# Completion semaphores for the activation-tile loads in the two-sequence hybrid RG-LRU / short-conv / conv-FFN trunk kernel

A Trainium2 kernel in raw Bass for eight cores, reviewed for correctness before it was run.

## The reference

~~~python
import math
import jax, jax.numpy as jnp
from jax import lax
import numpy as np
D_MODEL = 1024
BATCH = 16
SEQ = 2048
DEPTH = 4
CHUNK = 64
D_MIX = D_MODEL
LRU_HEADS = 8
LRU_WIDTH = D_MIX // 2
LRU_HEAD_DIM = LRU_WIDTH // LRU_HEADS
SC_GROUPS = 8
SC_WIDTH = D_MIX - LRU_WIDTH
SC_GROUP_DIM = SC_WIDTH // SC_GROUPS
LRU_CONV = 4
SC_CONV = 3
MLP_CONV = 3
D_FF = 3 * D_MODEL
LRU_C = 8.0
IN_COLS = 2 * LRU_WIDTH + 3 * SC_WIDTH
EPS = 1e-6
kernel_name = "hybrid_rglru_shortconv_convffn_trunk"
def rms_norm(x, g):
    xf = x.astype(jnp.float32)
    y = xf * lax.rsqrt(jnp.mean(xf * xf, axis=-1, keepdims=True) + EPS)
    return (y * g.astype(jnp.float32)).astype(x.dtype)
def causal_dwconv(x, w, b=None):
    k_width = w.shape[0]
    s = x.shape[1]
    xp = jnp.pad(x, ((0, 0), (k_width - 1, 0), (0, 0)))
    y = xp[:, 0:s] * w[0]
    for k in range(1, k_width):
        y = y + xp[:, k:k + s] * w[k]
    if b is not None:
        y = y + b
    return y
def block_diag_linear(x, w, b):
    bsz, s, _ = x.shape
    h, dh, _ = w.shape
    xh = x.reshape(bsz, s, h, dh)
    y = jnp.einsum('bshd,hde->bshe', xh, w) + b
    return y.reshape(bsz, s, h * dh)
def linear_scan(a, b):
    def combine(left, right):
        a_l, b_l = left
        a_r, b_r = right
        return a_l * a_r, a_r * b_l + b_r
    _, h = lax.associative_scan(combine, (a, b), axis=1)
    return h
def rg_lru(x, w_a, b_a, w_x, b_x, lam):
    xf = x.astype(jnp.float32)
    r = jax.nn.sigmoid(block_diag_linear(xf, w_a.astype(jnp.float32), b_a.astype(jnp.float32)))
    i = jax.nn.sigmoid(block_diag_linear(xf, w_x.astype(jnp.float32), b_x.astype(jnp.float32)))
    log_a = -LRU_C * r * jax.nn.softplus(-lam.astype(jnp.float32))
    a = jnp.exp(log_a)
    mult = jnp.sqrt(jnp.clip(-jnp.expm1(2.0 * log_a), 0.0, None))
    h = linear_scan(a, mult * (i * xf))
    return h.astype(x.dtype)
def setup_inputs(seed: int = 0) -> dict:
    key = jax.random.key(seed)
    ks = jax.random.split(key, 24)
    f32 = jnp.float32
    def nrm(k, shape, fan_in):
        return jax.random.normal(k, shape, f32) * (fan_in ** -0.5)
    def gain(k, shape):
        return 1.0 + 0.05 * jax.random.normal(k, shape, f32)
    def bias(k, shape):
        return 0.01 * jax.random.normal(k, shape, f32)
    u = jax.random.uniform(ks[7], (DEPTH, LRU_WIDTH), f32, 0.9, 0.999)
    s = u ** (1.0 / LRU_C)
    lam = jnp.log(s) - jnp.log1p(-s)
    return {
        "x": jax.random.normal(ks[0], (BATCH, SEQ, D_MODEL), f32),
        "norm1_g": gain(ks[1], (DEPTH, D_MODEL)),
        "w_in": nrm(ks[2], (DEPTH, D_MODEL, IN_COLS), D_MODEL),
        "lru_conv_w": nrm(ks[3], (DEPTH, LRU_CONV, LRU_WIDTH), LRU_CONV),
        "lru_conv_b": bias(ks[4], (DEPTH, LRU_WIDTH)),
        "lru_w_a": nrm(ks[5], (DEPTH, LRU_HEADS, LRU_HEAD_DIM, LRU_HEAD_DIM), LRU_HEAD_DIM),
        "lru_b_a": bias(ks[6], (DEPTH, LRU_HEADS, LRU_HEAD_DIM)),
        "lru_w_x": nrm(ks[8], (DEPTH, LRU_HEADS, LRU_HEAD_DIM, LRU_HEAD_DIM), LRU_HEAD_DIM),
        "lru_b_x": bias(ks[9], (DEPTH, LRU_HEADS, LRU_HEAD_DIM)),
        "lru_lambda": lam,
        "sc_conv_w": nrm(ks[10], (DEPTH, SC_CONV, SC_WIDTH), SC_CONV),
        "lru_out_g": gain(ks[11], (DEPTH, LRU_WIDTH)),
        "sc_out_g": gain(ks[12], (DEPTH, SC_WIDTH)),
        "w_out": nrm(ks[13], (DEPTH, D_MIX, D_MODEL), D_MIX),
        "norm2_g": gain(ks[14], (DEPTH, D_MODEL)),
        "mlp_w_up": nrm(ks[15], (DEPTH, D_MODEL, D_FF), D_MODEL),
        "mlp_w_gate": nrm(ks[16], (DEPTH, D_MODEL, D_FF), D_MODEL),
        "mlp_conv_w": nrm(ks[17], (DEPTH, MLP_CONV, D_FF), MLP_CONV),
        "mlp_conv_b": bias(ks[18], (DEPTH, D_FF)),
        "mlp_w_down": nrm(ks[19], (DEPTH, D_FF, D_MODEL), D_FF),
        "final_g": gain(ks[20], (D_MODEL,)),
    }
def reference(x, norm1_g, w_in, lru_conv_w, lru_conv_b, lru_w_a, lru_b_a, lru_w_x, lru_b_x,
              lru_lambda, sc_conv_w, lru_out_g, sc_out_g, w_out, norm2_g, mlp_w_up, mlp_w_gate,
              mlp_conv_w, mlp_conv_b, mlp_w_down, final_g):
    h = x
    for l in range(DEPTH):
        u = rms_norm(h, norm1_g[l])
        proj = jnp.einsum('bsd,dc->bsc', u, w_in[l])
        o = 0
        lru_x = proj[..., o:o + LRU_WIDTH]; o += LRU_WIDTH
        lru_gate = proj[..., o:o + LRU_WIDTH]; o += LRU_WIDTH
        sc_b = proj[..., o:o + SC_WIDTH]; o += SC_WIDTH
        sc_c = proj[..., o:o + SC_WIDTH]; o += SC_WIDTH
        sc_v = proj[..., o:o + SC_WIDTH]
        xa = causal_dwconv(lru_x, lru_conv_w[l], lru_conv_b[l])
        ya = rg_lru(xa, lru_w_a[l], lru_b_a[l], lru_w_x[l], lru_b_x[l], lru_lambda[l])
        ya = ya * jax.nn.gelu(lru_gate, approximate=True)
        yb = sc_b * causal_dwconv(sc_c * sc_v, sc_conv_w[l])
        y = jnp.concatenate([rms_norm(ya, lru_out_g[l]), rms_norm(yb, sc_out_g[l])], axis=-1)
        h = h + jnp.einsum('bsc,cd->bsd', y, w_out[l])
        v = rms_norm(h, norm2_g[l])
        up = jnp.einsum('bsd,df->bsf', v, mlp_w_up[l])
        gate = jnp.einsum('bsd,df->bsf', v, mlp_w_gate[l])
        act = jax.nn.gelu(causal_dwconv(up, mlp_conv_w[l], mlp_conv_b[l]), approximate=True) * gate
        h = h + jnp.einsum('bsf,fd->bsd', act, mlp_w_down[l])
    return rms_norm(h, final_g)
~~~

## The kernel before

This version failed with a semaphore race:

~~~text
SemaphoreRace: Activation (I-12758) waits for semaphore $107 c_x0 >= 224, which can be met by SP (I-12713) (incremented it to 144), SP (I-12717) (incremented it to 160), SP (I-12721) (incremented it to 176), SP (I-12737) (incremented it to 192), SP (I-12741) (incremented it to 208), SP (I-12754) (incremented it to 224) and also by SP (I-12721) (incremented it to 176), SP (I-12737) (incremented it to 192), SP (I-12741) (incremented it to 208), SP (I-12754) (incremented it to 224), SP (I-12762) (incremented it to 240), SP (I-12768) (incremented it to 256): on hardware the wait may pass after either.
~~~

~~~python
import numpy as np
from contextlib import ExitStack
import concourse.bass as bass
import concourse.mybir as mybir
from concourse.bass_utils import run_bass_kernel_spmd
F32 = mybir.dt.float32
BF16 = mybir.dt.bfloat16
AF = mybir.ActivationFunctionType
ALU = mybir.AluOpType
D = 1024
S = 2048
L = 4
NCORES = 8
SPC = 2
N = 512
NTS = S // N
KC = D // 128
NF = 24
EPS = 1e-6
SLOT = 1024
PIECE = 4 * SLOT
NPA = 7
NPM = 18
P_G1, P_CW, P_CB, P_BA, P_BX, P_LAM, P_SW, P_GA, P_GB, P_G2, P_MW, P_MB, P_FG = (
    0, 8, 24, 28, 32, 36, 40, 52, 56, 60, 68, 140, 164)
P_MD, P_M1, P_LD, P_L1, P_L2, P_SD, P_S1, NPV = 172, 220, 244, 256, 264, 268, 276, 280
SET_G = "gelu_apprx_tanh_and_others"
SET_E = "natural_log_exp_and_others"
class Eng:
    def __init__(self, name, h, sem, is_dma=False):
        self.name, self.h, self.sem, self.is_dma = name, h, sem, is_dma
        self.count = 0
        self.known = {}
        self.snaps = {}
class Buf:
    __slots__ = ("name", "w", "r", "ap")
    def __init__(self, name, ap=None):
        self.name = name
        self.ap = ap
        self.w = None
        self.r = {}
class Sched:
    def _deps(self, reads, writes):
        deps = {}
        def add(e, t):
            if e.is_dma:
                t = e.count
            if t > deps.get(e, 0):
                deps[e] = t
        for b in reads:
            if b.w is not None:
                add(*b.w)
        for b in writes:
            if b.w is not None:
                add(*b.w)
            for e, t in b.r.items():
                add(e, t)
        return deps
    def _wait(self, eng, deps):
        order = sorted(deps.items(), key=lambda it: it[0].is_dma)
        for e, t in order:
            if e is eng and eng.name == "pe":
                continue
            if t > eng.known.get(e, 0):
                eng.h.wait_ge(e.sem, t)
                self._learn(eng, e, t)
    def _learn(self, eng, e, t):
        known = eng.known
        if t > known.get(e, 0):
            known[e] = t
        for x, u in e.snaps.get(t, {}).items():
            if u > known.get(x, 0):
                known[x] = u
    def _mark(self, eng, tk, reads, writes):
        for b in reads:
            if tk > b.r.get(eng, 0):
                b.r[eng] = tk
        for b in writes:
            b.w = (eng, tk)
            b.r = {}
    def op(self, eng, reads, writes, fn):
        self._wait(eng, self._deps(reads, writes))
        ins = fn()
        eng.count += 1
        ins.then_inc(eng.sem, 1)
        eng.snaps[eng.count] = {x: u for x, u in eng.known.items() if x is not eng}
        self._mark(eng, eng.count, reads, writes)
    def dma(self, q, chan, reads, writes, fn):
        self._wait(q, self._deps(reads, writes))
        ins = fn()
        chan.count += 16
        ins.then_inc(chan.sem, 16)
        chan.snaps[chan.count] = {x: u for x, u in q.known.items() if x is not chan}
        self._mark(chan, chan.count, reads, writes)
class Pool:
    def __init__(self, name, bufs):
        self.name, self.bufs = name, bufs
        self.at = [0.0] * len(bufs)
        self.free = [True] * len(bufs)
    def best(self):
        i = None
        for k, f in enumerate(self.free):
            if f and (i is None or self.at[k] < self.at[i]):
                i = k
        return i
class Val:
    __slots__ = ("pool", "slot", "buf", "last_w", "since", "left", "end")
    def __init__(self, pool=None, buf=None):
        self.pool, self.buf = pool, buf
        self.slot = None
        self.last_w = None
        self.since = []
        self.left = 0
        self.end = 0.0
    @property
    def ap(self):
        return self.buf.ap
class Task:
    __slots__ = ("eng", "occ", "lat", "uses", "outs", "fn", "aset", "lane", "seq", "npred", "succ", "ready",
                 "start", "xfer", "tail")
class Graph:
    def __init__(self):
        self.tasks = []
    def add(self, eng, cost, uses, outs, fn, aset=None, lane=0, xfer=0.0, after=(), behind=None):
        t = Task()
        t.eng, (t.occ, t.lat) = eng, cost
        t.uses, t.outs, t.fn, t.aset, t.lane = uses, outs, fn, aset, lane
        t.seq = len(self.tasks)
        t.succ, t.npred, t.ready, t.xfer, t.tail = [], 0, 0.0, xfer, []
        if behind is not None:
            behind.tail.append(t)
            t.npred += 1
        preds = {}
        for v in uses:
            if v.last_w is not None:
                preds[v.last_w.seq] = v.last_w
        for v in outs:
            if v.last_w is not None:
                preds[v.last_w.seq] = v.last_w
            for r in v.since:
                preds[r.seq] = r
        for p in after:
            preds[p.seq] = p
        preds.pop(t.seq, None)
        for p in preds.values():
            p.succ.append(t)
            t.npred += 1
        for v in uses:
            v.since.append(t)
        for v in outs:
            v.last_w = t
            v.since = []
        for v in set(uses) | set(outs):
            v.left += 1
        self.tasks.append(t)
        return t
TABLE = 1.3
HOLD = 6.0
MARGIN = {0: 0.4, 1: 0.25}
def arrange(graph):
    engines = ("pe", "act", "dve", "pool", "sp")
    ready = {e: [] for e in engines}
    free = {e: 0.0 for e in engines}
    busy = {e: 0.0 for e in engines}
    wire = [0.0]
    current = [None]
    order = []
    for t in graph.tasks:
        if t.npred == 0:
            ready[t.eng].append(t)
    def begin(t):
        at = t.ready
        if t.eng == "pe":
            at += MARGIN[t.lane]
        for v in t.outs:
            if v.pool is not None and v.slot is None:
                i = v.pool.best()
                if i is None:
                    return None
                if v.pool.at[i] > at:
                    at = v.pool.at[i]
        return at
    def choose(e):
        f = free[e]
        cands = []
        for t in ready[e]:
            at = begin(t)
            if at is not None:
                cands.append((max(at, f), t, at))
        if not cands:
            return None
        if e in ("sp", "pool"):
            return min(cands, key=lambda c: (c[0], c[1].seq))[:2]
        lo = min(c[0] for c in cands)
        near = [c for c in cands if c[0] <= lo + 0.02]
        if e == "act":
            same = [c for c in near if c[1].aset is None or c[1].aset == current[0]]
            off = [c for c in near if not (c[1].aset is None or c[1].aset == current[0])]
            late = [c for c in off if lo - c[2] > HOLD]
            if late:
                near = late
            elif same:
                near = same
        c = min(near, key=lambda c: (c[1].lane, c[1].seq) if e == "pe" else (c[1].lane, c[1].seq))
        return c[:2]
    picks = {e: choose(e) for e in engines}
    left = len(graph.tasks)
    while left:
        best = None
        for e in engines:
            c = picks[e]
            if c is not None and (best is None or c[0] < best[0]):
                best = c
        assert best is not None, "stuck"
        at, t = best
        e = t.eng
        if t.aset is not None and t.aset != current[0]:
            order.append(t.aset)
            current[0] = t.aset
            at += TABLE
            busy[e] += TABLE
        touched = {e}
        for v in t.outs:
            if v.pool is not None and v.slot is None:
                v.slot = v.pool.best()
                v.pool.free[v.slot] = False
                v.buf = v.pool.bufs[v.slot]
                touched.update(engines)
        t.start = at
        free[e] = at + t.occ
        busy[e] += t.occ
        end = at + t.lat
        if t.xfer:
            go = max(end, wire[0])
            wire[0] = go + t.xfer
            end = wire[0] + 2.0
        order.append(t)
        ready[e].remove(t)
        left -= 1
        for v in set(t.uses) | set(t.outs):
            v.left -= 1
            if end > v.end:
                v.end = end
            if v.left == 0 and v.pool is not None:
                v.pool.at[v.slot] = v.end
                v.pool.free[v.slot] = True
                touched.update(engines)
        for s in t.succ:
            r = at + t.occ if (s.eng == "pe" and e == "pe") else end
            if r > s.ready:
                s.ready = r
            s.npred -= 1
            if s.npred == 0:
                ready[s.eng].append(s)
                touched.add(s.eng)
        for s in t.tail:
            if at > s.ready:
                s.ready = at
            s.npred -= 1
            if s.npred == 0:
                ready[s.eng].append(s)
                touched.add(s.eng)
        for x in touched:
            picks[x] = choose(x)
    graph.span = max(free.values())
    graph.busy = busy
    return order
C_MM = 0.2165
A_PS, A_PSB, A_PSS, A_SB, A_SBB, A_TINY = (0.50, 0.68), (0.59, 0.77), (0.68, 0.86), (0.54, 0.72), (0.71, 0.89), (0.18, 0.34)
V_TT, V_ST, V_SCAN, V_TINY = (0.61, 0.78), (0.67, 0.84), (1.20, 1.38), (0.11, 0.26)
def build_nc():
    nc = bass.Bass("TRN2", target_bir_lowering=False)
    es = ExitStack()
    def dram(name, shape, dt=F32, kind="ExternalInput"):
        return nc.dram_tensor(name, shape, dt, kind=kind).ap()
    xT = dram("xT", [SPC, D, S])
    pvec = dram("pvec", [128, L, NPV])
    bdw = dram("bdw", [128, L * 1024])
    w_a = dram("w_a", [L, NPA, 128, PIECE])
    w_m = dram("w_m", [L, NPM, 128, PIECE])
    yT = dram("yT", [SPC, D, S], kind="ExternalOutput")
    ca = dram("ca", [L, NPA, 128, PIECE], BF16, "Internal")
    cm = dram("cm", [L, NPM, 128, PIECE], BF16, "Internal")
    def sb(name, shape, dt=F32):
        return es.enter_context(nc.sbuf_tensor(name, shape, dt))
    def sem(name):
        return es.enter_context(nc.semaphore(name))
    eng = {
        "pe": Eng("pe", nc.tensor, sem("s_pe")),
        "act": Eng("act", nc.scalar, sem("s_act")),
        "dve": Eng("dve", nc.vector, sem("s_dve")),
        "pool": Eng("pool", nc.gpsimd, sem("s_pool")),
        "sp": Eng("sp", nc.sync, sem("s_sp")),
    }
    sc = Sched()
    def chan(name):
        return Eng(name, None, sem("c_" + name), is_dma=True)
    NTA, NTM, NRM, NRA = 15, 4, 5, 3
    h_sb = [sb(f"h{s}", [128, KC, N]) for s in range(SPC)]
    v_sb = [sb(f"v{s}", [128, KC, N], BF16) for s in range(SPC)]
    act_sb = sb("actb", [128, NF, N], BF16)
    yy_sb = sb("yy", [128, KC, N], BF16)
    bd_sb = sb("bd", [128, L, 2, 4, 128], BF16)
    rm_sb = [sb(f"rm{i}", [128, PIECE], BF16) for i in range(NRM)]
    ra_sb = [sb(f"ra{i}", [128, PIECE], BF16) for i in range(NRA)]
    pv_sb = sb("pv", [128, L, NPV])
    der_sb = sb("der", [128, L, 4, 4])
    tmp_sb = sb("tmpc", [128, L, 4])
    cst_sb = sb("cst", [128, 4])
    ones_sb = sb("ones", [128, 128], BF16)
    tl_up = [sb(f"tlu{s}", [128, NF, 2]) for s in range(SPC)]
    tl_lx = [sb(f"tll{s}", [128, 4, 3]) for s in range(SPC)]
    tl_cv = [sb(f"tlc{s}", [128, 4, 2]) for s in range(SPC)]
    cr_up = [sb(f"cru{s}", [128, L, NF, 2]) for s in range(SPC)]
    cr_lx = [sb(f"crl{s}", [128, L, 4, 3]) for s in range(SPC)]
    cr_cv = [sb(f"crc{s}", [128, L, 4, 2]) for s in range(SPC)]
    st_h = [sb(f"sth{s}", [128, L, 4]) for s in range(SPC)]
    scr = sb("scr", [128, NF])
    ta_sb = [sb(f"ta{i}", [128, N]) for i in range(NTA)]
    tm_sb = [sb(f"tm{i}", [128, N]) for i in range(NTM)]
    sq_sb = [sb(f"sq{i}", [128, N], BF16) for i in range(4)]
    xb_sb = [sb(f"xb{i}", [128, N], BF16) for i in range(2)]
    gg_sb = [sb(f"gg{i}", [128, N], BF16) for i in range(3)]
    ps_t = [es.enter_context(nc.psum_tensor(f"ps{i}", [128, N], F32)) for i in range(8)]
    def pool(name, tiles):
        return Pool(name, [Buf(f"{name}{i}", t) for i, t in enumerate(tiles)])
    p_ps, p_ta, p_tm = pool("ps", ps_t), pool("ta", ta_sb), pool("tm", tm_sb)
    p_sq, p_xb, p_gg = pool("sq", sq_sb), pool("xb", xb_sb), pool("gg", gg_sb)
    p_rm, p_ra = pool("rm", rm_sb), pool("ra", ra_sb)
    def fixed(name):
        return Val(buf=Buf(name))
    hv = [[fixed(f"h{s}_{k}") for k in range(KC)] for s in range(SPC)]
    vv = [[fixed(f"v{s}_{k}") for k in range(KC)] for s in range(SPC)]
    av = [fixed(f"a{f}") for f in range(NF)]
    yv = [fixed(f"y{k}") for k in range(KC)]
    v_tlu = [[fixed(f"tlu{s}_{f}") for f in range(NF)] for s in range(SPC)]
    v_tll = [[fixed(f"tll{s}_{j}") for j in range(4)] for s in range(SPC)]
    v_tlc = [[fixed(f"tlc{s}_{j}") for j in range(4)] for s in range(SPC)]
    v_cru = [[fixed(f"cru{s}_{l}") for l in range(L)] for s in range(SPC)]
    v_crl = [[fixed(f"crl{s}_{l}") for l in range(L)] for s in range(SPC)]
    v_crc = [[fixed(f"crc{s}_{l}") for l in range(L)] for s in range(SPC)]
    v_sth = [[[fixed(f"sth{s}_{l}_{j}") for j in range(4)] for l in range(L)] for s in range(SPC)]
    v_scr, v_pv, v_der, v_tmp, v_cst, v_ones, v_bd = (fixed(n) for n in
                                                     ("scr", "pv", "der", "tmp", "cst", "ones", "bd"))
    v_ca = [[fixed(f"ca{l}_{p}") for p in range(NPA)] for l in range(L)]
    v_cm = [[fixed(f"cm{l}_{p}") for p in range(NPM)] for l in range(L)]
    c_pv, c_bd = chan("pv"), chan("bd")
    c_x = [chan(f"x{s}") for s in range(SPC)]
    c_rm, c_sm = [chan(f"rm{i}") for i in range(NRM)], [chan(f"sm{i}") for i in range(NRM)]
    c_rf = [chan(f"rf{i}") for i in range(NRM)]
    c_ra, c_sa = [chan(f"ra{i}") for i in range(NRA)], [chan(f"sa{i}") for i in range(NRA)]
    c_out = [chan(f"out{i}") for i in range(NTA)]
    g = Graph()
    def bufs(vals):
        return [v.buf for v in vals]
    def op(e, cost, reads, writes, fn, aset=None, lane=0):
        def go():
            sc.op(eng[e], bufs(reads), bufs(writes), fn)
        return g.add(e, cost, reads, writes, go, aset, lane)
    def mm(n, reads, bank, pairs, lane, start=True, stop=True, after=()):
        def go():
            pe = eng["pe"]
            sc._wait(pe, sc._deps(bufs(reads), [bank.buf]))
            ins = None
            for i, (lhsT, rhs) in enumerate(pairs()):
                ins = nc.tensor.matmul(bank.ap[:, :], lhsT, rhs, start=(start and i == 0),
                                       stop=(stop and i == n - 1))
            pe.count += 1
            ins.then_inc(pe.sem, 1)
            pe.snaps[pe.count] = {x: u for x, u in pe.known.items() if x is not pe}
            sc._mark(pe, pe.count, bufs(reads), [bank.buf])
        occ = n * C_MM
        g.add("pe", (occ, occ + 0.25), reads, [bank], go, None, lane, 0.0, after)
    def dma(q, ch, reads, writes, fn, xfer, lane=0, behind=None):
        def go():
            sc.dma(eng[q], ch(), bufs(reads), bufs(writes), fn)
        return g.add(q, (0.08, 0.1), reads, writes, go, None, lane, xfer, (), behind)
    def pcol(l, c):
        return pv_sb[:, l, c:c + 1]
    def dcol(l, i, j):
        return der_sb[:, l, i, j:j + 1]
    vec, sca, ten = nc.vector, nc.scalar, nc.tensor
    def stt(reads, writes, out, in0, scalar, in1, op0=ALU.mult, op1=ALU.add, lane=0, cost=V_ST):
        op("dve", cost, reads, writes, lambda: vec.scalar_tensor_tensor(
            out=out(), in0=in0(), scalar=scalar, in1=in1(), op0=op0, op1=op1), None, lane)
    def tt(reads, writes, out, in0, in1, alu, lane=0, cost=V_TT):
        return op("dve", cost, reads, writes, lambda: vec.tensor_tensor(out=out(), in0=in0(), in1=in1(), op=alu), None, lane)
    def act(reads, writes, out, in_, func, cost, aset=None, lane=0, bias=None, scale=None):
        kw = {}
        if bias is not None:
            kw["bias"] = bias
        if scale is not None:
            kw["scale"] = scale
        op("act", cost, reads, writes, lambda: sca.activation(out=out(), in_=in_(), func=func, **kw), aset, lane)
    dma("sp", lambda: c_pv, [], [v_pv], lambda: nc.sync.dma_start(out=pv_sb[:, :, :], in_=pvec), 1.0)
    def load_x(s, t):
        for k in range(KC):
            dma("sp", lambda: c_x[s], [], [hv[s][k]], lambda k=k: nc.sync.dma_start(
                out=h_sb[s][:, k, :], in_=xT[s, k * 128:(k + 1) * 128, t * N:(t + 1) * N]), 0.9)
    load_x(0, 0)
    op("dve", V_TINY, [], [v_cst], lambda: vec.memset(cst_sb[:, 0:1], EPS))
    op("dve", V_TINY, [], [v_cst], lambda: vec.memset(cst_sb[:, 1:2], 1.0))
    op("dve", V_TINY, [], [v_cst], lambda: vec.memset(cst_sb[:, 2:3], 1e-30))
    op("dve", V_TINY, [], [v_ones], lambda: vec.memset(ones_sb[:, :], 1.0))
    lam = pv_sb[:, :, P_LAM:P_LAM + 4]
    op("act", A_TINY, [v_pv], [v_tmp], lambda: sca.activation(
        out=tmp_sb[:, :, :], in_=lam, func=AF.Exp, scale=-1.0), SET_E)
    op("act", A_TINY, [v_tmp, v_cst], [v_tmp], lambda: sca.activation(
        out=tmp_sb[:, :, :], in_=tmp_sb[:, :, :], func=AF.Ln, bias=cst_sb[:, 1:2], scale=1.0), SET_E)
    for idx, col in ((0, P_BA), (1, P_BX)):
        op("dve", V_TINY, [v_pv], [v_der], lambda idx=idx, col=col: vec.tensor_scalar(
            out=der_sb[:, :, idx, :], in0=pv_sb[:, :, col:col + 4], scalar1=0.5, scalar2=None, op0=ALU.mult))
    for idx, mul in ((2, 4.0), (3, -4.0)):
        op("dve", V_TINY, [v_tmp], [v_der], lambda idx=idx, mul=mul: vec.tensor_scalar(
            out=der_sb[:, :, idx, :], in0=tmp_sb[:, :, :], scalar1=mul, scalar2=None, op0=ALU.mult))
    def halves(ap):
        return ap.rearrange("p (a b) -> p a b", b=2048)
    last = {}
    def ring(first, l, count, pl, src, cache, vc, cl, cs, lane, cf=None):
        out = []
        q = "pool" if lane == 0 else "sp"
        for p in range(count):
            v = Val(pool=pl)
            behind = last.get(pl)
            if first:
                last[pl] = dma("pool", lambda v=v: (cf or cl)[v.slot], [], [v], lambda v=v, p=p: nc.gpsimd.dma_start(
                    out=halves(v.ap[:, :]), in_=halves(src[l, p])), 6.2, lane, behind)
                dma("sp", lambda v=v: cs[v.slot], [v], [vc[l][p]], lambda v=v, p=p: nc.sync.dma_start(
                    out=cache[l, p], in_=v.ap[:, :]), 3.2, lane)
            else:
                e = nc.gpsimd if q == "pool" else nc.sync
                last[pl] = dma(q, lambda v=v: cl[v.slot], [vc[l][p]], [v], lambda v=v, p=p, e=e: e.dma_start(
                    out=v.ap[:, :], in_=cache[l, p]), 3.2, lane, behind)
            out.append(v)
        return out
    def wslot(pieces, i, c):
        v = pieces[i // 4]
        o = (i % 4) * SLOT + c * 128
        return v.ap[:, o:o + 128]
    def stats(srcs, scale, lane=0):
        bank = Val(pool=p_ps)
        n = len(srcs)
        for i, (sv, ap, cost) in enumerate(srcs):
            q = Val(pool=p_sq)
            act([sv], [q], lambda q=q: q.ap[:, :], lambda ap=ap: ap, AF.Square, cost, None, lane)
            mm(1, [v_ones, q], bank, lambda q=q: [(ones_sb[:, :], q.ap[:, :])], lane, i == 0, i == n - 1)
        rs = Val(pool=p_ta)
        act([bank, v_cst], [rs], lambda: rs.ap[:, :], lambda: bank.ap[:, :], AF.Ln, A_PSB, SET_E, lane,
            bias=cst_sb[:, 0:1], scale=scale)
        act([rs], [rs], lambda: rs.ap[:, :], lambda: rs.ap[:, :], AF.Exp, A_SB, SET_E, lane, scale=-0.5)
        return rs
    def norm_h(s, l, gcol):
        rs = stats([(hv[s][k], h_sb[s][:, k, :], A_SB) for k in range(KC)], 1.0 / D)
        for k in range(KC):
            stt([hv[s][k], rs, v_pv], [vv[s][k]], lambda k=k: v_sb[s][:, k, :], lambda k=k: h_sb[s][:, k, :],
                pcol(l, gcol + k), lambda: rs.ap[:, :], ALU.mult, ALU.mult)
    done = []
    def phase_a(s, t, l):
        first = s == 0 and t == 0
        w = ring(first, l, NPA, p_ra, w_a, ca, v_ca, c_ra, c_sa, 0)
        norm_h(s, l, P_G1)
        def proj(j, blk):
            bank = Val(pool=p_ps)
            i = j * 5 + blk
            mm(KC, [w[i // 4]] + vv[s], bank,
                lambda: [(wslot(w, i, k), v_sb[s][:, k, :]) for k in range(KC)], 0, after=window)
            return bank
        for j in range(4):
            window = done[-2] if len(done) > 1 else ()
            bl = proj(j, 0)
            x = Val(pool=p_ta)
            if t < NTS - 1:
                act([bl], [v_tll[s][j]], lambda j=j: tl_lx[s][:, j, :], lambda bl=bl: bl.ap[:, N - 3:N], AF.Copy, A_TINY)
            act([bl, v_pv], [x], lambda x=x: x.ap[:, :], lambda bl=bl: bl.ap[:, :], AF.Identity, A_PSS,
                bias=pcol(l, P_CB + j), scale=pcol(l, P_CW + j * 4 + 3))
            for k in (2, 1, 0):
                o = 3 - k
                stt([bl, x, v_pv], [x], lambda x=x, o=o: x.ap[:, o:N], lambda bl=bl, o=o: bl.ap[:, 0:N - o],
                    pcol(l, P_CW + j * 4 + k), lambda x=x, o=o: x.ap[:, o:N])
            if t > 0:
                tt([x, v_crl[s][l]], [x], lambda x=x: x.ap[:, 0:3], lambda x=x: x.ap[:, 0:3],
                   lambda j=j: cr_lx[s][:, l, j, :], ALU.add, cost=V_TINY)
            xb = Val(pool=p_xb)
            act([x], [xb], lambda xb=xb: xb.ap[:, :], lambda x=x: x.ap[:, :], AF.Copy, A_SB)
            bg = proj(j, 1)
            gg = Val(pool=p_gg)
            act([bg], [gg], lambda gg=gg: gg.ap[:, :], lambda bg=bg: bg.ap[:, :], AF.Gelu_apprx_tanh, A_PS, SET_G)
            bc = proj(j, 2)
            c1 = Val(pool=p_ta)
            act([bc], [c1], lambda c1=c1: c1.ap[:, :], lambda bc=bc: bc.ap[:, :], AF.Copy, A_PS)
            bv = proj(j, 3)
            vb = Val(pool=p_ta)
            tt([c1, bv], [vb], lambda vb=vb: vb.ap[:, :], lambda c1=c1: c1.ap[:, :], lambda bv=bv: bv.ap[:, :], ALU.mult)
            br, bi = Val(pool=p_ps), Val(pool=p_ps)
            for gi, b in ((0, br), (1, bi)):
                mm(1, [v_bd, xb], b, lambda gi=gi, j=j, xb=xb: [(bd_sb[:, l, gi, j, :], xb.ap[:, :])], 0)
            r, ig = Val(pool=p_ta), Val(pool=p_ta)
            act([br, v_der], [r], lambda r=r: r.ap[:, :], lambda br=br: br.ap[:, :], AF.Tanh, A_PSB, SET_G,
                bias=dcol(l, 0, j), scale=0.5)
            act([bi, v_der], [ig], lambda ig=ig: ig.ap[:, :], lambda bi=bi: bi.ap[:, :], AF.Tanh, A_PSB, SET_G,
                bias=dcol(l, 1, j), scale=0.5)
            th = Val(pool=p_ta)
            act([r, v_der], [th], lambda th=th: th.ap[:, :], lambda r=r: r.ap[:, :], AF.Tanh, A_SBB, SET_G,
                bias=dcol(l, 2, j), scale=dcol(l, 2, j))
            stt([ig, x], [ig], lambda ig=ig: ig.ap[:, :], lambda ig=ig: ig.ap[:, :], 1.0, lambda x=x: x.ap[:, :],
                ALU.add, ALU.mult, cost=V_TT)
            if t < NTS - 1:
                act([vb], [v_tlc[s][j]], lambda j=j: tl_cv[s][:, j, :], lambda vb=vb: vb.ap[:, N - 2:N], AF.Copy, A_TINY)
            act([vb, v_pv], [c1], lambda c1=c1: c1.ap[:, :], lambda vb=vb: vb.ap[:, :], AF.Identity, A_SBB,
                scale=pcol(l, P_SW + j * 3 + 2))
            for k in (1, 0):
                o = 2 - k
                stt([vb, c1, v_pv], [c1], lambda c1=c1, o=o: c1.ap[:, o:N], lambda vb=vb, o=o: vb.ap[:, 0:N - o],
                    pcol(l, P_SW + j * 3 + k), lambda c1=c1, o=o: c1.ap[:, o:N])
            if t > 0:
                tt([c1, v_crc[s][l]], [c1], lambda c1=c1: c1.ap[:, 0:2], lambda c1=c1: c1.ap[:, 0:2],
                   lambda j=j: cr_cv[s][:, l, j, :], ALU.add, cost=V_TINY)
            bb = proj(j, 4)
            yb = tt([c1, bb], [yv[4 + j]], lambda j=j: yy_sb[:, 4 + j, :], lambda c1=c1: c1.ap[:, :],
               lambda bb=bb: bb.ap[:, :], ALU.mult)
            ea, e2 = Val(pool=p_ta), Val(pool=p_ta)
            act([r, v_der], [ea], lambda ea=ea: ea.ap[:, :], lambda r=r: r.ap[:, :], AF.Exp, A_SBB, SET_E,
                bias=dcol(l, 3, j), scale=dcol(l, 3, j))
            act([ea], [e2], lambda e2=e2: e2.ap[:, :], lambda ea=ea: ea.ap[:, :], AF.Square, A_SB)
            stt([e2, th], [th], lambda th=th: th.ap[:, :], lambda e2=e2: e2.ap[:, :], 1.0, lambda th=th: th.ap[:, :],
                ALU.add, ALU.mult, cost=V_TT)
            act([th, v_cst], [th], lambda th=th: th.ap[:, :], lambda th=th: th.ap[:, :], AF.Ln, A_SBB, SET_E,
                bias=cst_sb[:, 2:3], scale=0.25)
            act([th], [th], lambda th=th: th.ap[:, :], lambda th=th: th.ap[:, :], AF.Exp, A_SB, SET_E, scale=0.5)
            tt([ig, th], [ig], lambda ig=ig: ig.ap[:, :], lambda ig=ig: ig.ap[:, :], lambda th=th: th.ap[:, :], ALU.mult)
            init = st_h[s][:, l, j:j + 1] if t > 0 else 0.0
            op("dve", V_SCAN, [ea, ig] + ([v_sth[s][l][j]] if t > 0 else []), [e2],
               lambda ea=ea, ig=ig, e2=e2, init=init: vec.tensor_tensor_scan(
                   out=e2.ap[:, :], data0=ea.ap[:, :], data1=ig.ap[:, :], initial=init, op0=ALU.mult, op1=ALU.add))
            if t < NTS - 1:
                op("dve", V_TINY, [e2], [v_sth[s][l][j]], lambda e2=e2, j=j: vec.tensor_copy(
                    out=st_h[s][:, l, j:j + 1], in_=e2.ap[:, N - 1:N]))
            ya = tt([e2, gg], [yv[j]], lambda j=j: yy_sb[:, j, :], lambda e2=e2: e2.ap[:, :], lambda gg=gg: gg.ap[:, :],
                    ALU.mult)
            done.append((ya, yb))
        if t < NTS - 1:
            def small(reads, writes, out, in0, in1, alu):
                tt(reads, writes, lambda: out, lambda: in0, lambda: in1, alu, cost=V_TINY)
            tl, cr = tl_lx[s], cr_lx[s][:, l, :, :]
            small(v_tll[s] + [v_pv], [v_crl[s][l]], cr, tl[:, :, :],
                  pv_sb[:, l, P_LD:P_LD + 12].rearrange("p (j c) -> p j c", c=3), ALU.mult)
            s8 = scr[:, 0:8].rearrange("p (j c) -> p j c", c=2)
            small(v_tll[s] + [v_pv], [v_scr], s8, tl[:, :, 1:3],
                  pv_sb[:, l, P_L1:P_L1 + 8].rearrange("p (j c) -> p j c", c=2), ALU.mult)
            small([v_scr], [v_crl[s][l]], cr[:, :, 0:2], cr[:, :, 0:2], s8, ALU.add)
            s4 = scr[:, 8:12].rearrange("p (j c) -> p j c", c=1)
            small(v_tll[s] + [v_pv], [v_scr], s4, tl[:, :, 2:3],
                  pv_sb[:, l, P_L2:P_L2 + 4].rearrange("p (j c) -> p j c", c=1), ALU.mult)
            small([v_scr], [v_crl[s][l]], cr[:, :, 0:1], cr[:, :, 0:1], s4, ALU.add)
            tl, cr = tl_cv[s], cr_cv[s][:, l, :, :]
            small(v_tlc[s] + [v_pv], [v_crc[s][l]], cr, tl[:, :, :],
                  pv_sb[:, l, P_SD:P_SD + 8].rearrange("p (j c) -> p j c", c=2), ALU.mult)
            small(v_tlc[s] + [v_pv], [v_scr], s4, tl[:, :, 1:2],
                  pv_sb[:, l, P_S1:P_S1 + 4].rearrange("p (j c) -> p j c", c=1), ALU.mult)
            small([v_scr], [v_crc[s][l]], cr[:, :, 0:1], cr[:, :, 0:1], s4, ALU.add)
        for grp, gcol in ((1, P_GB), (0, P_GA)):
            rs = stats([(yv[grp * 4 + j], yy_sb[:, grp * 4 + j, :], A_SB) for j in range(4)], 1.0 / 512)
            for j in range(4):
                k = grp * 4 + j
                stt([yv[k], rs, v_pv], [yv[k]], lambda k=k: yy_sb[:, k, :], lambda k=k: yy_sb[:, k, :],
                    pcol(l, gcol + j), lambda rs=rs: rs.ap[:, :], ALU.mult, ALU.mult)
        for oc in range(KC):
            bank = Val(pool=p_ps)
            i = 20 + oc
            mm(KC, [w[i // 4]] + yv, bank, lambda i=i: [(wslot(w, i, k), yy_sb[:, k, :]) for k in range(KC)], 0)
            tt([bank, hv[s][oc]], [hv[s][oc]], lambda oc=oc: h_sb[s][:, oc, :], lambda oc=oc: h_sb[s][:, oc, :],
               lambda bank=bank: bank.ap[:, :], ALU.add)
        norm_h(s, l, P_G2)
    def phase_m(s, t, l):
        first = s == 0 and t == 0
        w = ring(first, l, NPM, p_rm, w_m, cm, v_cm, c_rm, c_sm, 1, c_rf)
        gates = {}
        def up(f, which):
            bank = Val(pool=p_ps)
            i = 2 * f + which
            mm(KC, [w[i // 4]] + vv[s], bank,
                lambda: [(wslot(w, i, k), v_sb[s][:, k, :]) for k in range(KC)], 1)
            return bank
        def pre(f):
            b = up(f, 0)
            a = Val(pool=p_tm)
            if t < NTS - 1:
                act([b], [v_tlu[s][f]], lambda: tl_up[s][:, f, :], lambda: b.ap[:, N - 2:N], AF.Copy, A_TINY, lane=1)
            act([b, v_pv], [a], lambda: a.ap[:, :], lambda: b.ap[:, :], AF.Identity, A_PSS, lane=1,
                bias=pcol(l, P_MB + f), scale=pcol(l, P_MW + f * 3 + 2))
            for k in (1, 0):
                o = 2 - k
                stt([b, a, v_pv], [a], lambda o=o: a.ap[:, o:N], lambda o=o: b.ap[:, 0:N - o],
                    pcol(l, P_MW + f * 3 + k), lambda o=o: a.ap[:, o:N], lane=1)
            if t > 0:
                tt([a, v_cru[s][l]], [a], lambda: a.ap[:, 0:2], lambda: a.ap[:, 0:2],
                   lambda: cr_up[s][:, l, f, :], ALU.add, lane=1, cost=V_TINY)
            act([a], [a], lambda: a.ap[:, :], lambda: a.ap[:, :], AF.Gelu_apprx_tanh, A_SB, SET_G, lane=1)
            return a
        def post(f, a):
            b = up(f, 1)
            tt([a, b], [av[f]], lambda: act_sb[:, f, :], lambda: a.ap[:, :], lambda: b.ap[:, :], ALU.mult, lane=1)
        held = {}
        for f in range(NF):
            held[f] = pre(f)
            if f > 0:
                post(f - 1, held[f - 1])
        post(NF - 1, held[NF - 1])
        if t < NTS - 1:
            tl, cr = tl_up[s], cr_up[s][:, l, :, :]
            tt(v_tlu[s] + [v_pv], [v_cru[s][l]], lambda: cr, lambda: tl[:, :, :],
               lambda: pv_sb[:, l, P_MD:P_MD + 48].rearrange("p (f c) -> p f c", c=2), ALU.mult, lane=1, cost=V_TINY)
            s24 = scr[:, 0:NF].rearrange("p (f c) -> p f c", c=1)
            tt(v_tlu[s] + [v_pv], [v_scr], lambda: s24, lambda: tl[:, :, 1:2],
               lambda: pv_sb[:, l, P_M1:P_M1 + 24].rearrange("p (f c) -> p f c", c=1), ALU.mult, lane=1, cost=V_TINY)
            tt([v_scr], [v_cru[s][l]], lambda: cr[:, :, 0:1], lambda: cr[:, :, 0:1], lambda: s24, ALU.add, lane=1,
               cost=V_TINY)
        for oc in range(KC):
            bank = Val(pool=p_ps)
            for lo, hi in ((0, 16), (16, 24)):
                sl = sorted({(48 + oc * 3 + f // 8) // 4 for f in range(lo, hi)})
                mm(hi - lo, [w[i] for i in sl] + av[lo:hi], bank, lambda lo=lo, hi=hi, oc=oc: [
                    (wslot(w, 48 + oc * 3 + f // 8, f % 8), act_sb[:, f, :]) for f in range(lo, hi)],
                    1, lo == 0, hi == NF)
            tt([bank, hv[s][oc]], [hv[s][oc]], lambda oc=oc: h_sb[s][:, oc, :], lambda oc=oc: h_sb[s][:, oc, :],
               lambda bank=bank: bank.ap[:, :], ALU.add, lane=1)
    def final(s, t):
        rs = stats([(hv[s][k], h_sb[s][:, k, :], A_SB) for k in range(KC)], 1.0 / D)
        for k in range(KC):
            o = Val(pool=p_ta)
            stt([hv[s][k], rs, v_pv], [o], lambda o=o: o.ap[:, :], lambda k=k: h_sb[s][:, k, :],
                pcol(0, P_FG + k), lambda: rs.ap[:, :], ALU.mult, ALU.mult)
            dma("sp", lambda o=o: c_out[o.slot], [o], [], lambda o=o, k=k: nc.sync.dma_start(
                out=yT[s, k * 128:(k + 1) * 128, t * N:(t + 1) * N], in_=o.ap[:, :]), 0.9)
        if t < NTS - 1:
            load_x(s, t + 1)
    dma("pool", lambda: c_bd, [], [v_bd], lambda: nc.gpsimd.dma_start(
        out=bd_sb[:, :, :, :, :].rearrange("p l g j c -> p (l g j c)").rearrange("p (a b) -> p a b", b=2048),
        in_=halves(bdw)), 6.0)
    for t in range(NTS):
        for l in range(L):
            phase_a(0, t, l)
            if t == 0 and l == 0:
                load_x(1, 0)
            if l > 0 or t > 0:
                phase_m(1, t if l > 0 else t - 1, (l - 1) % L)
                if l == 0:
                    final(1, t - 1)
            phase_a(1, t, l)
            phase_m(0, t, l)
            if l == L - 1:
                final(0, t)
    phase_m(1, NTS - 1, L - 1)
    final(1, NTS - 1)
    order = arrange(g)
    for t in order:
        if isinstance(t, str):
            sca.preload_act_table_set(t)
        else:
            t.fn()
    for c in c_out:
        if c.count:
            nc.sync.wait_ge(c.sem, c.count)
    es.close()
    nc_graph.append((g, order))
    return nc
nc_graph = []
def pack_params(inp):
    pv = np.zeros((128, L, NPV), np.float32)
    def ch(v, n):
        return np.ascontiguousarray(v.reshape(n, 128).T)
    for l in range(L):
        pv[:, l, P_G1:P_G1 + 8] = ch(inp["norm1_g"][l], 8)
        cw = inp["lru_conv_w"][l]
        sw = inp["sc_conv_w"][l]
        mw = inp["mlp_conv_w"][l]
        for j in range(4):
            sl = slice(j * 128, (j + 1) * 128)
            for k in range(4):
                pv[:, l, P_CW + j * 4 + k] = cw[k, sl]
            for k in range(3):
                pv[:, l, P_SW + j * 3 + k] = sw[k, sl]
                pv[:, l, P_LD + j * 3 + k] = cw[0, sl]
            for k in range(2):
                pv[:, l, P_L1 + j * 2 + k] = cw[1, sl]
                pv[:, l, P_SD + j * 2 + k] = sw[0, sl]
            pv[:, l, P_L2 + j] = cw[2, sl]
            pv[:, l, P_S1 + j] = sw[1, sl]
        pv[:, l, P_CB:P_CB + 4] = ch(inp["lru_conv_b"][l], 4)
        pv[:, l, P_BA:P_BA + 4] = ch(inp["lru_b_a"][l].reshape(512), 4)
        pv[:, l, P_BX:P_BX + 4] = ch(inp["lru_b_x"][l].reshape(512), 4)
        pv[:, l, P_LAM:P_LAM + 4] = ch(inp["lru_lambda"][l], 4)
        pv[:, l, P_GA:P_GA + 4] = ch(inp["lru_out_g"][l], 4)
        pv[:, l, P_GB:P_GB + 4] = ch(inp["sc_out_g"][l], 4)
        pv[:, l, P_G2:P_G2 + 8] = ch(inp["norm2_g"][l], 8)
        for f in range(24):
            sl = slice(f * 128, (f + 1) * 128)
            for k in range(3):
                pv[:, l, P_MW + f * 3 + k] = mw[k, sl]
            for k in range(2):
                pv[:, l, P_MD + f * 2 + k] = mw[0, sl]
            pv[:, l, P_M1 + f] = mw[1, sl]
        pv[:, l, P_MB:P_MB + 24] = ch(inp["mlp_conv_b"][l], 24)
        pv[:, l, P_FG:P_FG + 8] = ch(inp["final_g"], 8)
    return pv
BLK_OFFS = (0, 512, 1536, 2048, 1024)
def relayout_weights(inp):
    f = lambda a: np.asarray(a, dtype=np.float32)
    w_in, w_out = f(inp["w_in"]), f(inp["w_out"])
    up, gate, down = f(inp["mlp_w_up"]), f(inp["mlp_w_gate"]), f(inp["mlp_w_down"])
    a = np.empty((L, 28, 128, KC, 128), np.float32)
    for j in range(4):
        for b, off in enumerate(BLK_OFFS):
            c = off + j * 128
            a[:, j * 5 + b] = w_in[:, :, c:c + 128].reshape(L, KC, 128, 128).transpose(0, 2, 1, 3)
    for oc in range(KC):
        a[:, 20 + oc] = w_out[:, :, oc * 128:(oc + 1) * 128].reshape(L, KC, 128, 128).transpose(0, 2, 1, 3)
    m = np.empty((L, 72, 128, 8, 128), np.float32)
    for i in range(NF):
        sl = slice(i * 128, (i + 1) * 128)
        m[:, 2 * i] = up[:, :, sl].reshape(L, KC, 128, 128).transpose(0, 2, 1, 3)
        m[:, 2 * i + 1] = gate[:, :, sl].reshape(L, KC, 128, 128).transpose(0, 2, 1, 3)
    for oc in range(KC):
        for q in range(3):
            m[:, 48 + oc * 3 + q] = down[:, q * 1024:(q + 1) * 1024, oc * 128:(oc + 1) * 128].reshape(
                L, 8, 128, 128).transpose(0, 2, 1, 3)
    def pieces(x, n):
        return np.ascontiguousarray(x.reshape(L, n, 4, 128, 1024).transpose(0, 1, 3, 2, 4)).reshape(L, n, 128, PIECE)
    bd = np.zeros((128, L, 2, 4, 128), np.float32)
    for gi, name in enumerate(("lru_w_a", "lru_w_x")):
        w = f(inp[name])
        for j in range(4):
            for two in range(2):
                q = slice(two * 64, two * 64 + 64)
                bd[q, :, gi, j, q] = w[:, 2 * j + two].transpose(1, 0, 2)
    return {"w_a": pieces(a, NPA), "w_m": pieces(m, NPM), "bdw": bd.reshape(128, L * 1024)}
_NC_CACHE = {}
def kernel(**inp):
    inp = {k: np.asarray(v) for k, v in inp.items()}
    x = inp["x"].astype(np.float32, copy=False)
    if "full" not in _NC_CACHE:
        _NC_CACHE["full"] = build_nc()
    nc = _NC_CACHE["full"]
    pv = pack_params(inp)
    shared = relayout_weights(inp)
    shared["pvec"] = pv
    in_maps = []
    for c in range(NCORES):
        xs = x[c * SPC:(c + 1) * SPC]
        m = dict(shared)
        m["xT"] = np.ascontiguousarray(xs.transpose(0, 2, 1))
        in_maps.append(m)
    res = run_bass_kernel_spmd(nc, in_maps, core_ids=list(range(NCORES)))
    out = np.empty((NCORES * SPC, S, D), np.float32)
    for c in range(NCORES):
        out[c * SPC:(c + 1) * SPC] = res.results[c]["yT"].transpose(0, 2, 1)
    return out
~~~

## The change

Each core runs two sequences through four layers in 512-token windows, and a list scheduler interleaves the mixer of one sequence with the MLP of the other. The eight 128-row chunks of a window's input used to share one DMA semaphore per sequence. The change gives every chunk its own channel, `c_x[s][k]`, so a reader of a chunk waits for exactly the transfer that fills it. The schedule, buffers and arithmetic stay as they were.

~~~diff
--- before.py
+++ after.py
@@ -344,9 +344,9 @@
                                                      ("scr", "pv", "der", "tmp", "cst", "ones", "bd"))
     v_ca = [[fixed(f"ca{l}_{p}") for p in range(NPA)] for l in range(L)]
     v_cm = [[fixed(f"cm{l}_{p}") for p in range(NPM)] for l in range(L)]
     c_pv, c_bd = chan("pv"), chan("bd")
-    c_x = [chan(f"x{s}") for s in range(SPC)]
+    c_x = [[chan(f"x{s}_{k}") for k in range(KC)] for s in range(SPC)]
     c_rm, c_sm = [chan(f"rm{i}") for i in range(NRM)], [chan(f"sm{i}") for i in range(NRM)]
     c_rf = [chan(f"rf{i}") for i in range(NRM)]
     c_ra, c_sa = [chan(f"ra{i}") for i in range(NRA)], [chan(f"sa{i}") for i in range(NRA)]
     c_out = [chan(f"out{i}") for i in range(NTA)]
@@ -394,9 +394,9 @@
         op("act", cost, reads, writes, lambda: sca.activation(out=out(), in_=in_(), func=func, **kw), aset, lane)
     dma("sp", lambda: c_pv, [], [v_pv], lambda: nc.sync.dma_start(out=pv_sb[:, :, :], in_=pvec), 1.0)
     def load_x(s, t):
         for k in range(KC):
-            dma("sp", lambda: c_x[s], [], [hv[s][k]], lambda k=k: nc.sync.dma_start(
+            dma("sp", lambda k=k: c_x[s][k], [], [hv[s][k]], lambda k=k: nc.sync.dma_start(
                 out=h_sb[s][:, k, :], in_=xT[s, k * 128:(k + 1) * 128, t * N:(t + 1) * N]), 0.9)
     load_x(0, 0)
     op("dve", V_TINY, [], [v_cst], lambda: vec.memset(cst_sb[:, 0:1], EPS))
     op("dve", V_TINY, [], [v_cst], lambda: vec.memset(cst_sb[:, 1:2], 1.0))
~~~

## The check

The check is the build for the chip, then a run in the instruction-level simulator with its race detector on. The run must end, and the outputs must be finite and agree with the reference within bounds. The ways it can end:

A. it passes
B. a data race: two accesses to the same memory (SBUF, PSUM or DRAM) that nothing orders, a PSUM bank conflict among them
C. a semaphore race: a wait that different increments can meet, or an increment or clear that is not ordered with a wait and can change what the wait sees
D. deadlock or hang: instructions wait on each other for ever, whether the build finds the cycle, the simulator stops, or the run times out
E. NaN or inf turns up in an output or on the way
F. wrong values: finite, but they differ from the reference by more than the check allows
G. a read of memory that was never written or still holds another tile's data, or an access out of bounds
H. the build refuses the kernel: no space, an operand or instruction that the hardware rules do not allow, or a check of the builder such as low-precision accumulation
I. the chip stops the program with an error

## The review, before the run

**The reported race.** `_deps` raises a DMA dependency to `t = e.count`, the number issued so far. With eight unordered loads on one semaphore, a wait for 224 after six of the second window's eight could be met by a different six. Now `load_x` uses `lambda k=k: c_x[s][k]`. The default argument binds `k`, `s` is the function's parameter, and `dma` calls `ch()` without arguments. Nothing else uses `c_x`.

**Counts on `c_x[s][k]`.** `load_x` runs once at the start for each sequence and again in `final` for t = 0, 1, 2. Each channel therefore gets four transfers, at 16, 32, 48 and 64. The load for t+1 writes `hv[s][k]`, so SP first waits for the DVE residual add, the ACT `Square` and the DVE `stt` of `final`. All follow the first `Square` of the window, whose wait needed the previous load. One transfer per semaphore is in flight, so only one set of increments can meet each wait.

**Other DMA channels, searched for the same fault.**
- `c_out[o.slot]`: the slot's next writer waits on `b.r[c_out]`, and the next store needs that writer's chain. One is in flight.
- `c_ra`, `c_rm`, `c_rf`: one per ring slot. A reload waits for the PE readers, which waited for the earlier load. `c_rf` keeps the Pool casts apart from the SP loads on `c_rm`.
- `c_sa`, `c_sm`: a fifth store from a slot needs a reload, and the reload waits for the fourth store. A cache reader waiting for `e.count` is therefore unambiguous.
- `c_pv`, `c_bd`: one transfer each.

**Engine semaphores.** Each is incremented only by its own in-order engine. ACT and DVE wait on themselves; PE skips that, but never reads PSUM. `_learn` copies the snapshot of exactly the awaited tick, and that instruction was issued after those waits.

**Semaphore space.** 5 + 2 + 16 + 15 (rm, sm, rf) + 6 (ra, sa) + 15 (out) = 59, up from 45. The old message puts the eighth at $107, so the last should be near $158, below 256.

**Deadlock.** `arrange` does not look at channels, so the emission order is unchanged. It is topological, and waits name only increments already emitted.

**PSUM.** One bank per tile, eight slots. The doubtful pair is the ACT tail copy of `bl` or `b` against the DVE `stt` reading the same bank, since no dependency joins them. The tail copy has the lower `seq`, and the earlier readers of `v_tll` and `v_tlu` finish a phase before. It is therefore emitted before the Identity whose tick DVE awaits. Down-projection groups split 16 + 8 matmuls with `start` only on the first, in their own bank.

**Later windows.** The t > 0 paths use `cr_*` and `st_h`; `v_crl`, `v_crc`, `v_cru` and `v_sth` appear in the declared reads and writes. Carry algebra for the four-tap convolution is right: column 0 gets w0·x[-3] + w1·x[-2] + w2·x[-1], column 1 drops one term, column 2 two. `scr` is shared but tracked and used only by DVE.

**Uninitialised reads.** Column 3 of `cst_sb` is never read. Carries are read only after an earlier window wrote them.

**Numerics.** 1 − a² = tanh(−log a)(1 + a²) is what `(e2 + 1) * th` computes; 0.25 inside the Ln supplies the sigmoid's half, and 1e-30 guards zero. `BLK_OFFS`, the down-projection slots and the block-diagonal gates match the reference layout. Products use bf16 operands with fp32 accumulation and an fp32 residual.

**Least trusted.** The earlier report came near the end of the first window, so the later windows may have had less exercise under the detector. The tail-copy order there rests on the scheduler's choice rather than on a dependency. The bf16 error over four layers cannot be measured by reading.

Chances: A 0.83, B 0.04, C 0.05, D 0.01, E 0.01, F 0.04, G 0.01, H 0.01, I 0.00

Forecast: A

## The result

The version passed the check. It also gave the right result on a Trainium2 chip.

## Why

**The input loads, where the earlier run failed.** The earlier message settles the cause. ACT waited for `c_x0 >= 224`. The first window's eight loads bring that semaphore to 128, so 224 asks for six of the next eight. The message lists one set of six that ends at 224 and another that ends at 256. Nothing made the first set finish before the last two loads. `_deps` had put the total issued so far into the wait with `t = e.count`, and two more loads followed on the same semaphore.

After the change, `lambda k=k: c_x[s][k]` gives each chunk its own semaphore. Each channel takes one transfer from the opening `load_x` and one from `final` at t = 0, 1 and 2, so its values are 16, 32, 48 and 64.

The next transfer on a channel writes the same `hv[s][k]`. Before issuing it, `sc.dma` makes SP wait for the residual add and for the `Square` and `stt` reads in `final`. Those come after the first readers of the window, which waited for the previous transfer. So each wait can be met by one set of increments only.

**What would have broken it.** `go` runs after the whole graph is built, and `ch()` is called there. Written as `lambda: c_x[s][k]`, every call from one `load_x` would see the last `k`. All eight transfers would then share one semaphore again (not run). Keeping one semaphore and waiting for a chunk's own count would not help either, because a later load's increments can stand in for an earlier one's.

**The other DMA semaphores.** They follow the rule the change adopts: `c_ra`, `c_rm`, `c_rf`, `c_sa`, `c_sm` and `c_out` each belong to one slot. `Pool` hands the same `Buf` to each new `Val` in a slot, so the earlier readers stay in `b.r`. A reload waits for the PE readers and for the cache store from that slot. An output tile's next writer waits for `c_out`.

**PSUM banks read by two engines.** The skill's PSUM page says even two reads of one bank and quadrant by different engines collide. The tail copy (`AF.Copy` of the last columns) and the DVE `stt` read the same bank, and no edge in the graph joins them. What keeps them apart is that ACT runs in order and the tail copy is emitted before the `Identity` whose tick DVE waits for. A scheduler choice that put the tail copy after `Identity` would open the conflict (not run). The passing run reported none.

**Space and numerics.** The 54 channels and the five engine semaphores now come to 59; with `c_x0`, the eighth, at $107 in the earlier version, the last falls near $158. In the gate, `(e2 + 1) * th` equals 1 − a², because `th` is tanh(−log a), and `scale=0.25` inside `AF.Ln` carries the half from the sigmoid. The outputs met the bounds.

**Not settled.** The earlier message names one wait. It does not show whether other `c_x` waits would also have been reported. No run leaves out a single piece, and the size of the error against the bound is not shown.

## On a chip

A simulator pass leaves open how DMA completions from up to 16 engines interleave on the chip; the skill's DMA page says transfers in flight on one semaphore can satisfy a wait before the intended data has landed. Here a run on a Trainium2 chip also gave the right result, but for ordering the stronger ground is the code, which keeps one transfer in flight per `c_x[s][k]`.

## The review in hindsight

The forecast was right. The deciding step was to check more than the new indexing: "One transfer per semaphore is in flight, so only one set of increments can meet each wait." The review derived this from the write dependency on `hv[s][k]` and from the four transfers per channel. It then looked for the same fault in every other DMA channel, which is what a fix of one reported race needs.

It also checked that `k` is bound in the lambda; without that binding the change would be undone.

One point is stated more narrowly than it need be, though it is true. For `c_sa` and `c_sm` it speaks of "a fifth store from a slot" and "the fourth store" without counting to those ordinals. The argument holds for any store and its successor, because the reload between them waits for the earlier store's read of the slot. The PSUM tail-copy order was correctly named as a scheduler's choice and not a dependency, and the passing run does not change that.

## What to carry to other kernels

When several DMAs can be in flight on one semaphore, a wait for a partial count does not say which of them has landed; give each in-flight buffer its own semaphore. Then show that the next transfer on that semaphore is issued only after the previous one has been waited for. In code that builds closures first and runs them later, check that a loop variable used as the channel index is bound when the closure is made. After a fix for one reported wait, go through the other channels for the same pattern, since a report may name only one.
